# A change to a kernel

A Trainium2 kernel in raw Bass. Each change is traced through the code before it is run; then its result is given, and at the end why.

## The inputs

From the reference program:

~~~python
D_MODEL = 1024
BATCH = 1
SEQ = 256
DEPTH = 2
GRID_W = 64
CTX_LEN = 256
N_MIXERS = 3
MOD_CHUNKS = 6
NORM_EPS = 1e-6
SGU_CHUNK = 128
SGU_WIDTH = 2 * D_MODEL
SGU_GROUPS = 8
SGU_GROUP_DIM = SGU_WIDTH // SGU_GROUPS
POOL_WINDOWS = (2, 4, 8, 16)
POOL_WIDTH = D_MODEL
POOL_GROUPS = len(POOL_WINDOWS)
POOL_GROUP_DIM = POOL_WIDTH // POOL_GROUPS
HEAD_DIM = 128
N_Q_HEADS = D_MODEL // HEAD_DIM
N_KV_HEADS = 2
Q_PER_KV = N_Q_HEADS // N_KV_HEADS
AXIS_DIM = HEAD_DIM // 2
ROPE_THETA = 10000.0
ATTN_BLOCK = 128
PEER_HEADS = 8
PEER_KEYS = 128
PEER_EXPERTS = PEER_KEYS * PEER_KEYS
PEER_TOPK = 16
PEER_QDIM = 256
PEER_HALF = PEER_QDIM // 2
PEER_CHUNK = 128
kernel_name = 'hybrid_diffusion_sgu_pool_gqa_peer'
_drawn_inputs = setup_inputs
def setup_inputs(seed: int = 0) -> dict:
    key = jax.random.key(seed)
    ks = iter(jax.random.split(key, 32))
    def nrm(shape, scale):
        return jax.random.normal(next(ks), shape, jnp.float32) * scale
    d = D_MODEL
    n_sgu = len(range(0, DEPTH, N_MIXERS))
    n_pool = len(range(1, DEPTH, N_MIXERS))
    n_attn = len(range(2, DEPTH, N_MIXERS))
    qkv_w = (N_Q_HEADS + 2 * N_KV_HEADS) * HEAD_DIM
    return {
        'x': nrm((BATCH, SEQ, d), 1.0),
        'c': nrm((BATCH, d), 1.0),
        'ctx': nrm((BATCH, CTX_LEN, d), 1.0),
        'c_ctx': nrm((d,), 1.0),
        'ada_w': nrm((DEPTH, d, MOD_CHUNKS * d), 0.5 * d ** -0.5),
        'ada_b': nrm((DEPTH, MOD_CHUNKS * d), 0.02),
        'norm1_g': 1.0 + nrm((DEPTH, d), 0.05),
        'norm2_g': 1.0 + nrm((DEPTH, d), 0.05),
        'sgu_w_in': nrm((n_sgu, d, 2 * SGU_WIDTH), d ** -0.5),
        'sgu_v_gain': 1.0 + nrm((n_sgu, SGU_WIDTH), 0.05),
        'sgu_w_s': nrm((n_sgu, SGU_GROUPS, SGU_CHUNK, SGU_CHUNK), SGU_CHUNK ** -0.5),
        'sgu_b_s': 1.0 + nrm((n_sgu, SGU_GROUPS, SGU_CHUNK), 0.05),
        'sgu_w_out': nrm((n_sgu, SGU_WIDTH, d), SGU_WIDTH ** -0.5),
        'pool_w_in': nrm((n_pool, d, POOL_WIDTH), d ** -0.5),
        'pool_w_grp': nrm((n_pool, POOL_GROUPS, POOL_GROUP_DIM, POOL_GROUP_DIM), POOL_GROUP_DIM ** -0.5),
        'pool_scale': 1.0 + nrm((n_pool, POOL_WIDTH), 0.05),
        'pool_w_out': nrm((n_pool, POOL_WIDTH, d), POOL_WIDTH ** -0.5),
        'attn_w_qkv': nrm((n_attn, d, qkv_w), d ** -0.5),
        'attn_q_gain': 1.0 + nrm((n_attn, HEAD_DIM), 0.05),
        'attn_k_gain': 1.0 + nrm((n_attn, HEAD_DIM), 0.05),
        'attn_w_o': nrm((n_attn, N_Q_HEADS * HEAD_DIM, d), (N_Q_HEADS * HEAD_DIM) ** -0.5),
        'peer_w_q': nrm((DEPTH, d, PEER_HEADS * PEER_QDIM), d ** -0.5),
        'peer_k1': nrm((DEPTH, PEER_HEADS, PEER_KEYS, PEER_HALF), PEER_HALF ** -0.5),
        'peer_k2': nrm((DEPTH, PEER_HEADS, PEER_KEYS, PEER_HALF), PEER_HALF ** -0.5),
        'peer_u': nrm((DEPTH, PEER_EXPERTS, d), d ** -0.5),
        'peer_v': nrm((DEPTH, PEER_EXPERTS, d), PEER_HEADS ** -0.5),
        'final_gain': 1.0 + nrm((d,), 0.05),
    }
def setup_inputs(seed=0):
    import zlib
    import numpy as np
    out = dict(_drawn_inputs(seed))
    spreads = {}
    factors = {'norm2_g': 2.966, 'sgu_v_gain': 4.01, 'sgu_b_s': 4.168, 'pool_scale': 4.04}
    for name, (base, spread) in spreads.items():
        noise = np.random.default_rng([zlib.crc32(name.encode()), seed]).standard_normal(out[name].shape)
        drawn = base * np.exp(spread * noise) if base else spread * noise
        out[name] = __import__('jax').numpy.asarray(drawn.astype(out[name].dtype))
    for name, factor in factors.items():
        out[name] = (out[name] * factor).astype(out[name].dtype)
    return out
~~~

## The kernel

This version passes the check below. Parts that the changes do not touch are left out, as marked.

~~~python
from contextlib import ExitStack
import concourse.bass as bass
import numpy as np
from concourse import mybir
P = 128
D = 1024
KT = D // P
T = 256
TT = T // P
LAYERS = 2
CHUNKS = 6
EPS = 1e-6
# ... lines 13 to 22 left out
RAW = 4
BANKS = 4
HALF = 512
BAND = KEYS // 2
# ... lines 27 to 32 left out
BASE = {}
TOTAL = 0
for _name, _layer, _tiles in STREAM:
    BASE[_name, _layer] = TOTAL
    TOTAL += _tiles
def build(nc, xt_d, c_d, ada_d, adab_d, n1_d, n2_d, fg_d, w_in_d, vg_d, ws_d, bs_d, w_out_d, p_in_d, p_grp_d,
# ... lines 39 to 42 left out
    ds = bass.ds
    stream_dram = {("w_v", 0): w_in_d[SGU_FT:2 * SGU_FT], ("w_u", 0): w_in_d[0:SGU_FT], ("w_out", 0): w_out_d,
                   ("p_in", 1): p_in_d, ("p_out", 1): p_out_d}
    for layer in range(LAYERS):
# ... lines 47 to 50 left out
    with ctx:
        def sb(name, shape, dt=fp32, at=None):
            return (at or ctx).enter_context(nc.sbuf_tensor(name, shape, dt))
        def sem(name):
            return ctx.enter_context(nc.semaphore(name))
        XT = sb("XT", [P, KT, T])
        with ExitStack() as one:
            raw = [sb(f"raw{s}", [P, KT * P], at=one) for s in range(RAW)]
        wL = [sb(f"wL{s}", [P, KT * P], f32r) for s in range(RAW)]
        wH = [sb(f"wH{s}", [P, KT * P], f32r) for s in range(RAW)]
# ... lines 61 to 92 left out
        mean_w = sb("mean_w", [P, P])
# ... lines 94 to 102 left out
        with ExitStack() as mix:
            UV = sb("UV", [P, 32, T], at=mix)
# ... lines 105 to 107 left out
            sq = sb("sq", [P, KT, T], at=mix)
# ... lines 109 to 134 left out
            S = sb("S", [P, TT, 2 * HEADS, KEYS], at=tk)
# ... lines 136 to 147 left out
            R = sb("R", [P, EXP_TILES, T], at=rr)
# ... lines 149 to 151 left out
        ring = [ctx.enter_context(nc.psum_tensor(f"ring{b}", [P, 512], fp32)) for b in range(BANKS)]
        O = [ctx.enter_context(nc.psum_tensor(f"O{b}", [P, 512], fp32)) for b in range(2)]
        O23 = ctx.enter_context(nc.psum_tensor("O23", [P, D], fp32))
        O += [O23[:, 0:HALF], O23[:, HALF:]]
        s_first = sem("s_first")
        s_bias = sem("s_bias")
        s_x = sem("s_x")
# ... lines 159 to 164 left out
        s_front = [sem(f"s_front{x}") for x in range(16)]
        s_half = sem("s_half")
        s_hl = sem("s_hl")
        s_sum = sem("s_sum")
        s_query = sem("s_query")
        s_query_sum = sem("s_query_sum")
        s_acc = sem("s_acc")
        s_row = sem("s_row")
        s_cond = sem("s_cond")
        s_filled = sem("s_filled")
        s_shift = sem("s_shift")
        s_raw = [sem(f"s_raw{x}") for x in range(RAW)]
        s_h = sem("s_h")
        s_l0 = sem("s_l0")
        s_l1 = sem("s_l1")
        s_low = sem("s_low")
        s_low_p = sem("s_low_p")
        s_pe = sem("s_pe")
        s_bank_a = sem("s_bank_a")
        s_bank_v = sem("s_bank_v")
        s_res = sem("s_res")
        s_sq = sem("s_sq")
        s_ms = sem("s_ms")
        s_tot = sem("s_tot")
        s_std = sem("s_std")
        s_inv = sem("s_inv")
        s_rstd = sem("s_rstd")
        s_first_l = sem("s_first_l")
        s_unit = sem("s_unit")
        s_fraw = [sem(f"s_fraw{x}") for x in range(9)]
        s_gain = sem("s_gain")
        s_rooted = sem("s_rooted")
        s_xn = sem("s_xn")
        s_hf = sem("s_hf")
        s_hH = sem("s_hH")
        s_hin = sem("s_hin")
        s_vc = sem("s_vc")
        s_ssq = sem("s_ssq")
        s_vstd = sem("s_vstd")
        s_vn = sem("s_vn")
        s_mixed = sem("s_mixed")
        s_sv = sem("s_sv")
        s_gf = sem("s_gf")
        s_gH = sem("s_gH")
        s_gL = sem("s_gL")
        s_sc = sem("s_sc")
        s_scc = sem("s_scc")
# ... lines 212 to 230 left out
        def pool_bank(n):
            return (O[0], O[1], O[2], O[3], ring[2], ring[3], O[0], O[1])[n]
        def gate_bank(g, tt):
            return (ring[0], ring[1], ring[2], ring[3], O[0], O[1], O[2], O[3])[2 * g + tt]
        def score_bank(b, tt):
            return O[2 * (b % 2) + tt]
        def wide_before(layer, t):
            return layer * WIDE_TILES + t - NARROW
        def modcol(layer, chunk, j=0, n=KT):
            at = (layer * CHUNKS + chunk) * KT + j
            return mod[:, at:at + n]
        wsn = sq[:, :, :].rearrange("p a b -> p (a b)").rearrange("p (c n) -> p c n", c=TT)
# ... lines 243 to 261 left out
        FRONT_RAW = range(3, 12)
        def raw_count(t):
            skipped = sum(x % RAW == t % RAW for x in FRONT_RAW)
            return 16 * (t // RAW + 1) - (16 * skipped if t >= FRONT_RAW.stop else 0)
        BLOCK_TILES = 4 * BLOCK_GROUPS
        V_LO, V_HI = BAND, 124
# ... lines 268 to 271 left out
        SEARCH = BAND
        NARROW = 4
        WIDE_TILES = EXP_TILES - NARROW
        STEP_US = [1.71 + 1.32 * (n == 10) for n in range(23)]
        STEP_US += [2.38 + 1.5 * (n % 4 == 0) for n in range(16)] + [2.34, 2.34, 0.6, 2.9, 2.6] + [1.81, 2.5, 1.22] * 8 + [2.8]
        SUM_US, TILE_US, FIRST_SUM_US = 0.42, 2.84, 13.0
        SUMS_AFTER = {}
        clock, tile = 0.0, NARROW
        for n, us in enumerate(STEP_US):
            clock += us
            while tile < BAND - 4 and FIRST_SUM_US + (tile - NARROW) * TILE_US <= clock:
                SUMS_AFTER.setdefault(n, []).append(tile)
                clock, tile = clock + SUM_US, tile + 1
        SUMS_REST = range(tile, BAND)
        GATE_UNIT = 2.0 ** 14
        HALVES = (0, BASE["p_in", 1] - BASE["u", 0])
        BY_POOL = (BASE["u", 0], BASE["u", 1] - SEARCH)
        WHOLE = (BASE["u", 0] + SEARCH, BASE["u", 1] + SEARCH - (BASE["p_in", 1] - BASE["u", 0] - SEARCH))
        @block.sync
        def _(sp):
            def load(src, base, i, s, first=False):
                if not first:
                    sp.wait_ge(s_pe, 4 * i + (base + s - 3))
                tile = src[s] if first else src[ds(4 * i + s, 1)]
                sp.dma_start(raw[s % RAW][:, :], tile).then_inc(s_raw[s % RAW], 16)
            def load_early(m):
                if m >= ADA_FRONT + 4:
                    sp.wait_ge(s_acc, m - 6 + 1)
                sp.dma_start(ada_m[gate_slot(m)][:, :], ada_d[m]).then_inc(s_gates[gate_slot(m)], 16)
            def load_ada(place, m):
                sp.wait_ge(s_acc, m - len(place) + 1)
                sp.dma_start(place[m % len(place)][:, :], ada_d[m]).then_inc(s_ada[m % 4], 16)
            def load_front(n):
                sp.dma_start(ada_f[n][:, :], ada_d[n // 2 + (KT, 0)[n % 2]]).then_inc(s_front[n], 16)
            def load_gate(t):
                if t in FRONT_RAW:
                    if t == FRONT_RAW[-1]:
                        sp.wait_ge(s_acc, 1)
                    sp.dma_start(front_raw[t - 3][:, :], stream_dram["w_v", 0][t]).then_inc(s_fraw[t - 3], 16)
                else:
                    if t >= RAW:
                        sp.wait_ge(s_pe, t - RAW + 1)
                    sp.dma_start(raw[t % RAW][:, :], stream_dram["w_v", 0][t]).then_inc(s_raw[t % RAW], 16)
            def load_ada_v(x, k):
                sp.wait_ge(s_acc, KT * x + (ADA_V0 + k - 3))
                sp.dma_start(ada_v[k % 4][:, :], ada_d[ds(KT * x + (ADA_V0 + k), 1)]).then_inc(s_ada[k % 4], 16)
            sp.dma_start(csT[:, :], c_d).then_inc(s_first, 16)
            sp.dma_start(XT[:, :, :], xt_d).then_inc(s_x, 16)
            for g in range(4):
                if g == 0:
                    load_gate(0)
                load_front(4 * g)
                load_front(4 * g + 1)
                load_gate(3 * g + (g == 0))
                load_front(4 * g + 2)
                load_front(4 * g + 3)
                if g:
                    load_gate(3 * g + 1)
                load_gate(3 * g + 2)
            for dst, src in small_loads:
                sp.dma_start(dst, src).then_inc(s_small, 16)
            m = ADA_FRONT
            for t in range(BLOCK_TILES, 16):
                if t == BLOCK_TILES:
                    load_early(m)
                    m += 1
                if t < BLOCK_TILES + 3:
                    load_early(m)
                    m += 1
                load_gate(t)
            for t in range(2):
                load_early(m)
                m += 1
            for t in range(16):
                load(stream_dram["w_u", 0], W_U, t // 4, t % 4)
# ... lines 347 to 349 left out
            for t in range(16):
                load(stream_dram["w_out", 0], W_OUT, t // 4, t % 4)
# ... lines 352 to 354 left out
            for name, layer, tiles in STREAM[3:]:
                src, base = stream_dram[name, layer], BASE[name, layer]
                done = 0
                if name == "w_q":
                    for s in range(4):
                        load(src, base, 0, s)
                    if layer == 0:
                        sp.wait_ge(s_acc, ADA_U0)
                        sp.dma_start(keys[:, 0], k1_d[0]).then_inc(s_keys, 16)
                        sp.dma_start(keys[:, 1], k2_d[0]).then_inc(s_keys, 16)
                        sp.wait_ge(s_mixed, SGU_FT)
                    else:
                        sp.wait_ge(s_pooled, PG)
                    sp.wait_ge(s_raw[0], raw_count(base))
                    sp.dma_start(spare[:, :], src[4]).then_inc(s_raw[0], 16)
                    for s in range(1, 4):
                        load(src, base, 1, s)
                    done = 8
                if name == "u":
                    with sp.Fori(0, BAND // 4) as i:
                        for s in range(4):
                            load(src, base, i, s)
                    for k in range(KT):
                        for s in range(4):
                            load(src, base, BAND // 4 + k, s)
                        if k == 0:
                            sp.wait_ge(s_sel, layer + 1)
                        load_ada(ada_u, ADA_U[layer] + k)
                    done = BAND + 4 * KT
                if (name, layer) == ("v", 0):
                    with sp.Fori(0, V_LO // 4) as i:
                        for s in range(4):
                            load(src, base, i, s)
                    with sp.Fori(0, (V_HI - V_LO) // 12) as x:
                        for s in range(12):
                            load(src, base, 3 * x + V_LO // 4, s)
                            if s in ADA_SLOTS:
                                load_ada_v(x, ADA_SLOTS.index(s))
                    done = V_HI
                with sp.Fori(done // 4, tiles // 4) as i:
                    for s in range(4):
                        load(src, base, i, s)
            for p in range(4):
                sp.wait_ge(s_hf, p + 1)
                sp.dma_start(out_d[:, 2 * p:2 * p + 2, :], hf[:, 2 * p:2 * p + 2, :]).then_inc(s_out, 16)
            sp.wait_ge(s_out, 64)
        @block.gpsimd
        def _(pool):
            pool.memset(ident[:, :], 0.0).then_inc(s_const, 1)
            pool.memset(mean_w[:, :], 1.0 / D).then_inc(s_const, 1)
            pool.memset(eps[:, :], EPS).then_inc(s_const, 1)
            pool.iota(iota[:, :], [[1, KEYS]], base=0, channel_multiplier=0,
                      allow_small_or_imprecise_dtypes=True).then_inc(s_const, 1)
            pool.wait_ge(s_const, 4)
            pool.affine_select(out=ident[:, :], in_=ident[:, :], compare_op=ALU.not_equal, fill=1.0, base=0,
                               pattern=[[-1, P]], channel_multiplier=1).then_inc(s_const, 1)
            def low_second(base, i, s, n=1, place=None):
                pool.wait_ge(s_h, 4 * i + (base + s + 1))
                nc.gpsimd.tensor_tensor(wL[s % RAW][:, HALF:], (place or raw[s % RAW])[:, HALF:],
                                        wH[s % RAW][:, HALF:].bitcast(fp32), ALU.subtract).then_inc(s_l1, n)
            def low_early(s, n=1):
                pool.wait_ge(s_h, W_OUT + s + 1)
                for at in range(0, D, 2 * P):
                    ins = nc.gpsimd.tensor_tensor(wL[s][:, at:at + 2 * P], raw[s][:, at:at + 2 * P],
                                                  wH[s][:, at:at + 2 * P].bitcast(fp32), ALU.subtract)
                ins.then_inc(s_l1, n)
            def low_out(i, s, n=1):
                pool.wait_ge(s_h, 4 * i + (W_OUT + s + 1))
                nc.gpsimd.tensor_tensor(wL[s][:, :], raw[s][:, :], wH[s][:, :].bitcast(fp32), ALU.subtract).then_inc(s_l1, n)
            def front_low(t):
                pool.wait_ge(s_h, t + 1)
                for at in (0, HALF):
                    src = front_raw[t - 3] if t in FRONT_RAW else raw[t % RAW]
                    nc.gpsimd.tensor_tensor(wL[t % RAW][:, at:at + HALF], src[:, at:at + HALF],
                                            wH[t % RAW][:, at:at + HALF].bitcast(fp32), ALU.subtract).then_inc(s_first_l, 1)
            def low_whole(base, i, s):
                pool.wait_ge(s_h, 4 * i + (base + s + 1))
                nc.gpsimd.tensor_tensor(wL[s % RAW][:, :], raw[s % RAW][:, :], wH[s % RAW][:, :].bitcast(fp32),
# ... lines 433 to 464 left out
        def _(act):
            def split_high(base, i, s, place=None):
                act.wait_ge(s_raw[s % RAW], 16 * i + raw_count(base + s))
                nc.scalar.activation(wH[s % RAW][:, :], (place or raw[s % RAW])[:, :], ACT.Copy).then_inc(s_h, 1)
            def ahead(base, i, s):
                split_high(base, i, s + 3)
            def square(j):
                return nc.scalar.activation(sq[:, j, :], XT[:, j, :], ACT.Square).then_inc(s_sq, 1)
            def root(n):
                for tt in range(TT):
                    act.wait_ge(s_ms, TT * n + tt + 1)
                    nc.scalar.activation(std[:, tt:tt + 1], O[tt][:, 0:1], ACT.Sqrt, bias=eps[:, :]).then_inc(s_std, 1)
            def high_h(n, k):
                act.wait_ge(s_xn, KT * n + k + 1)
                nc.scalar.activation(hH[:, k, :], sq[:, k, :], ACT.Identity,
                                     bias=modcol(n // 2, 3 * (n % 2), k, 1)).then_inc(s_hH, 1)
            def norm(n):
                root(n)
                if n % 2:
                    split_high(BASE["w_q", n // 2], 0, 2)
                if n < NORMS - 1:
                    for k in range(KT):
                        high_h(n, k)
            def gated_high(f, count):
                act.wait_ge(s_gf, count)
                nc.scalar.activation(gH[:, f, :], UV[:, SGU_FT + f, :], ACT.Copy).then_inc(s_gH, 1)
            def warm():
                nc.scalar.activation(tick[:, 6:7], eps[:, :], ACT.Gelu)
            def warm_root():
                nc.scalar.activation(tick[:, 6:7], eps[:, :], ACT.Sqrt)
            for dst, src in bias_loads:
                act.dma_start(dst, src).then_inc(s_bias, 16)
            act.wait_ge(s_first, 16)
            nc.scalar.activation(csT[:, :], csT[:, :], ACT.Silu).then_inc(s_silu, 1)
            act.wait_ge(s_const, 5)
            warm_root()
            act.wait_ge(s_x, 16)
            for j in range(KT):
                square(j)
            split_high(W_V, 0, 0)
            root(0)
            def front_h(k):
                act.wait_ge(s_acc, 2 * k + 1)
                nc.scalar.activation(gs[:, 0, k:k + 1], modcol(0, 1, k, 1), ACT.Identity, scale=n1[:, k:k + 1],
                                     bias=adab[:, KT + k:KT + k + 1]).then_inc(s_gain, 1)
                act.wait_ge(s_rooted, k + 1)
                act.wait_ge(s_gain, 2 * k + 1)
                nc.scalar.activation(sq[:, k, :], sq[:, k, :], ACT.Copy, scale=gs[:, 0, k:k + 1]).then_inc(s_xn, 1)
                act.wait_ge(s_acc, 2 * k + 2)
                nc.scalar.activation(modcol(0, 0, k, 1), modcol(0, 0, k, 1), ACT.Identity,
                                     bias=adab[:, k:k + 1]).then_inc(s_gain, 1)
                act.wait_ge(s_gain, 2 * k + 2)
                high_h(0, k)
            def front_high(t):
                if t in FRONT_RAW:
                    act.wait_ge(s_fraw[t - 3], 16)
                    if t >= RAW:
                        act.wait_ge(s_pe, t - RAW + 1)
                    nc.scalar.activation(wH[t % RAW][:, :], front_raw[t - 3][:, :], ACT.Copy).then_inc(s_h, 1)
                else:
                    split_high(W_V, 0, t)
# ... lines 526 to 534 left out
            for x in range(2):
                nc.scalar.activation(cond[:, x * HALF:x * HALF + HALF], O[2 + x][:, :], ACT.Copy).then_inc(s_cond, 1)
            warm()
            for layer in range(LAYERS):
                if layer == 0:
# ... lines 540 to 544 left out
                    def tokens_squared(g):
                        for c in range(TT):
                            act.wait_ge(s_bank_a, 4 + 4 * g + 2 * c + 2)
                            nc.scalar.activation((sq, hf)[c][:, 2 * g:2 * g + 2, :].rearrange("p a b -> p (a b)"),
# ... lines 549 to 577 left out
                    for x in range(2):
                        nc.scalar.activation(O[2 + x][:, :], cond[:, x * HALF:x * HALF + HALF], ACT.Copy).then_inc(s_filled, 1)
# ... lines 580 to 652 left out
                def experts(lo, hi):
                    with act.Fori(lo // 4, hi // 4) as i:
                        for s in range(4):
                            ahead(BASE["u", layer], i, s)
                            act.wait_ge(s_pe, 4 * i + (BASE["u", layer] + s + 1))
                            nc.scalar.activation(R[:, ds(4 * i + s, 1), :], ring[s][:, 0:T], ACT.Gelu)\
                                .then_inc(s_bank_a, 1)
                def gelu(i, s):
                    row = R[:, ds(4 * i + (BAND + s), 1), :]
                    nc.scalar.activation(row, row, ACT.Gelu).then_inc(s_bank_a, 1)
                def search_experts(lo, hi, first=False):
                    with act.Fori(lo // 4, hi // 4) as i:
                        for s in range(4):
# ... lines 666 to 668 left out
                            if not first or s == 3:
                                row = R[:, ds(4 * i + (s - 3), 1), :]
                                nc.scalar.activation(row, row, ACT.Gelu).then_inc(s_bank_a, 1)
                            act.wait_ge(s_pe, 4 * i + (BASE["u", layer] + s + 1))
                            nc.scalar.activation(R[:, ds(4 * i + s, 1), :], ring[s][:, T:2 * T], ACT.Copy)\
# ... lines 674 to 694 left out
                def wide_experts(lo, hi):
                    with act.Fori(lo // 4, hi // 4) as i:
                        for s in range(4):
# ... lines 698 to 701 left out
                            nc.scalar.activation(R[:, ds(4 * i + (BAND + s), 1), :], ring[s][:, T:2 * T], ACT.Copy)\
# ... lines 703 to 709 left out
                def split_gated(i, s, first=False):
                    if not first:
                        act.wait_ge(s_pe, 4 * i + (BASE["v", layer] + s - 3))
                    nc.scalar.activation(gateH[s % 4][:, :], R[:, ds(4 * i + s, 1), :].rearrange("p a t -> p (a t)"),
# ... lines 714 to 751 left out
                for tt in range(TT):
                    nc.scalar.activation(otok[:, tt, 0:512], O[2 * tt][:, :], ACT.Copy).then_inc(s_oc_a, 1)
                act.wait_ge(s_pe, base + EXP_TILES)
                nc.scalar.activation(otok[:, 1, 512:1024], O[3][:, :], ACT.Copy).then_inc(s_oc_a, 1)
# ... lines 756 to 762 left out
        def _(dve):
            steps = [0]
            def step(ins):
                steps[0] += 1
                ins.then_inc(s_vstep, 1)
# ... lines 768 to 770 left out
            def low_first(base, i, s, n=1, place=None):
                width = D if base < W_OUT and base + 4 * i + s < W_OUT else HALF
                dve.wait_ge(s_h, 4 * i + (base + s + 1))
                nc.vector.tensor_tensor(wL[s % RAW][:, 0:width], (place or raw[s % RAW])[:, 0:width],
                                        wH[s % RAW][:, 0:width].bitcast(fp32), ALU.subtract).then_inc(s_l0, n)
            def front_low(t):
                dve.wait_ge(s_h, t + 1)
                nc.vector.tensor_tensor(wL[t % RAW][:, :], raw[t % RAW][:, :], wH[t % RAW][:, :].bitcast(fp32),
                                        ALU.subtract).then_inc(s_l0, 4)
            def low_tile(base, i, s):
                dve.wait_ge(s_h, 4 * i + (base + s + 1))
                nc.vector.tensor_tensor(wL[s % RAW][:, :], raw[s % RAW][:, :], wH[s % RAW][:, :].bitcast(fp32),
                                        ALU.subtract).then_inc(s_low, 1)
# ... lines 784 to 803 left out
            def modulations(lo_chunk, hi_chunk, norms, unit=None):
                lo, hi = lo_chunk * KT, hi_chunk * KT
                dve.wait_ge(s_acc, hi)
                last = step(nc.vector.tensor_tensor(mod[:, lo:hi], mod[:, lo:hi], adab[:, lo:hi], ALU.add))
# ... lines 808 to 810 left out
                for m in norms:
                    gain = (n1, n2)[m % 2]
                    last = step(nc.vector.scalar_tensor_tensor(gs[:, m, :], modcol(m // 2, 3 * (m % 2) + 1), 1.0,
                                                               gain[:, m // 2 * KT:m // 2 * KT + KT], ALU.add, ALU.mult))
                after(last)
            def inverse_root(n):
                dve.wait_ge(s_std, TT * (n + 1))
                nc.vector.reciprocal(inv[:, :], std[:, :]).then_inc(s_inv, 1)
            def scaled(n, k):
                nc.vector.scalar_tensor_tensor(sq[:, k, :], XT[:, k, :], gs[:, n, k:k + 1], O[2][:, 0:T], ALU.mult,
                                               ALU.mult).then_inc(s_xn, 1)
            def low_h(n, k):
                dve.wait_ge(s_hH, KT * n + k + 1)
                nc.vector.scalar_tensor_tensor(hL[:, k, :], sq[:, k, :], modcol(n // 2, 3 * (n % 2), k, 1),
                                               hH[:, k, :].bitcast(fp32), ALU.add, ALU.subtract).then_inc(s_hin, 1)
            def norm(n):
                inverse_root(n)
                dve.wait_ge(s_rstd, n + 1)
                if n == NORMS - 1:
                    for k in range(KT):
                        ins = nc.vector.scalar_tensor_tensor(hf[:, k, :], XT[:, k, :], fg[:, k:k + 1], O[2][:, 0:T], ALU.mult,
                                                             ALU.mult)
                        if k % 2:
                            ins.then_inc(s_hf, 1)
# ... lines 835 to 845 left out
            def add_square(n, j):
                total = O[1][:, T:2 * T]
                if j < 2:
                    return
                dve.wait_ge(s_sq, KT * n + j)
                if j == 2:
                    after(step(nc.vector.tensor_tensor(total, sq[:, 0, :], sq[:, 1, :], ALU.add)))
                elif j < KT - 1:
                    after(step(nc.vector.tensor_tensor(total, total, sq[:, j - 1, :], ALU.add)))
                else:
                    nc.vector.tensor_tensor(sq[:, KT - 2, :], total, sq[:, KT - 2, :], ALU.add).then_inc(s_tot, 1)
            def residual(layer, chunk, j, bank, half=0):
                return nc.vector.scalar_tensor_tensor(XT[:, j, :], bank[:, half * T:half * T + T],
                                                      modcol(layer, chunk, j, 1), XT[:, j, :], ALU.mult, ALU.add)
            dve.wait_ge(s_const, 5)
            nc.vector.tensor_copy(iota_b[:, :], iota[:, :])
            def window(x):
                return vtok[:, 1, x * T:x * T + T]
            def window_ready(g):
                def ends(row):
                    return row.rearrange("p (b e) -> p b e", e=PAD)[:, 0:T // PAD:T // PAD - 1, :]
                place, hi_t, lo_t = window(0), ends(window(1)), ends(window(2))
                if g == PG - 1:
                    step(nc.vector.tensor_scalar(place[:, 0:P], iota_b[:, :], 0.0, None, ALU.add))
                    after(step(nc.vector.tensor_scalar(place[:, P:T], iota_b[:, :], float(P), None, ALU.add)))
                half = float(1 << g)
                after(steps[0])
                step(nc.vector.memset(window(3 + g), 0.5 / half))
                step(nc.vector.tensor_scalar(hi_t, ends(place), half, float(T), ALU.add, ALU.min))
                after(step(nc.vector.tensor_scalar(lo_t, ends(place), -half, 0.0, ALU.add, ALU.max)))
                after(step(nc.vector.tensor_tensor(hi_t, hi_t, lo_t, ALU.subtract)))
                step(nc.vector.reciprocal(ends(window(3 + g)), hi_t))
            nc.vector.memset(tick[:, 1:2], 0.0).then_inc(s_bank_v, 4)
            nc.vector.memset(tick[:, 2:3], 0.0).then_inc(s_bank_a, 4)
            dve.wait_ge(s_bias, BIAS)
            nc.vector.scalar_tensor_tensor(adab[:, KT:2 * KT], adab[:, KT:2 * KT], 1.0, n1[:, 0:KT], ALU.add, ALU.mult)\
                .then_inc(s_unit, 1)
            dve.wait_ge(s_row, 2)
            def rooted(k):
                nc.vector.tensor_tensor(sq[:, k, :], XT[:, k, :], O[1][:, 0:T], ALU.mult).then_inc(s_rooted, 1)
            ada_front(0)
            ada_front(1)
            inverse_root(0)
            dve.wait_ge(s_x, 16)
            dve.wait_ge(s_rstd, 1)
            rooted(0)
            rooted(1)
            ada_front(2)
            low_h(0, 0)
            ada_front(3)
            for k in (2, 3, 4):
                rooted(k)
            low_h(0, 1)
            ada_front(4)
            for k in (5, 6, 7):
                rooted(k)
            ada_front(5)
            for k in range(3, KT):
                low_h(0, k - 1)
                ada_front(2 * k)
                ada_front(2 * k + 1)
            low_h(0, KT - 1)
            dve.wait_ge(s_cond, 2)
            m = ADA_FRONT
            for t in range(BLOCK_TILES, 16):
                front_low(t)
                ada_early(m)
                m += 1
            low_first(W_U, 0, 0)
            low_first(W_U, 0, 1)
            for layer in range(LAYERS):
                if layer == 0:
                    def gate_tile(f):
                        dve.wait_ge(s_mixed, f + 1)
                        g = f // (SGU_FT // SGU_G)
                        nc.vector.scalar_tensor_tensor(
                            hf[:, f % 8, :].rearrange("p (c t) -> p c t", c=TT),
                            O[f % 4][:, 0:T].rearrange("p (c t) -> p c t", c=TT), vg[:, f:f + 1],
                            bs[:, g:g + 1, :].to_broadcast([P, TT, P]), ALU.mult, ALU.add).then_inc(s_sv, 1)
# ... lines 925 to 933 left out
                    for t in range(16):
# ... lines 935 to 939 left out
                        if t == 0:
                            dve.wait_ge(s_vc, 8)
                            nc.vector.tensor_reduce(ssum[:, :], ssq[:, :].rearrange("p (c f) -> p c f", c=TT), AX.X,
                                                    ALU.add).then_inc(s_ssq, 1)
# ... lines 944 to 980 left out
                else:
# ... lines 982 to 992 left out
                    def pool(j):
# ... lines 994 to 996 left out
                        after(step(nc.vector.tensor_tensor(lev[0][:, :, 1:W - 1], z2[:, :, 0:W - 2], z2[:, :, 1:W - 1],
                                                           ALU.add)))
                        lo, hi, cur = 1, W - 1, 0
                        for m in range(1, g + 1):
                            r = 1 << (m - 1)
                            lo, hi = lo + r, hi - r
                            after(step(nc.vector.tensor_tensor(lev[1 - cur][:, :, lo:hi], lev[cur][:, :, lo - r:hi - r],
                                                               lev[cur][:, :, lo + r:hi + r], ALU.add)))
# ... lines 1005 to 1009 left out
                    def low_both(t):
# ... lines 1011 to 1014 left out
                        nc.vector.tensor_tensor(wL[s][:, HALF:], raw[s][:, HALF:], wH[s][:, HALF:].bitcast(fp32),
# ... lines 1016 to 1062 left out
                def query_sum(t):
                    dve.wait_ge(s_query, QUERY_WIDE * layer + t - QUERY_NARROW + 1)
                    nc.vector.tensor_tensor(UV[:, t, :], ring[t % 4][:, 0:T], UV[:, t, :], ALU.add).then_inc(s_query_sum, 1)
# ... lines 1066 to 1076 left out
                def topk_step(n):
# ... lines 1078 to 1081 left out
                    elif n < 39:
                        tt, h = (n - 23) // 8, (n - 23) % 8
                        some = HEADS // 2
                        if h % some == 0:
                            after(steps[0])
                            v = top_v[:, tt, :, :].rearrange("p (h s) k -> p h s k", s=2)[:, h:h + some]
                            after(step(nc.vector.tensor_tensor(
                                C[:, h:h + some, :].rearrange("p h (a b) -> p h a b", a=TOPK),
                                v[:, :, 0, :, None].to_broadcast([P, some, TOPK, TOPK]),
                                v[:, :, 1, None, :].to_broadcast([P, some, TOPK, TOPK]), ALU.add)))
# ... lines 1092 to 1112 left out
                    elif n < 68:
# ... lines 1114 to 1126 left out
                        else:
                            after(step(nc.vector.tensor_reduce(sel[:, side, tt, hh * half:hh * half + half], M[:, :, :],
                                                               AX.X, ALU.add)))
                    else:
                        dve.wait_ge(s_exp, layer + 1)
                        b = best[:, :, :, :].rearrange("p t h k -> p (t h) k")
                        after(step(nc.vector.tensor_reduce(zsum[:, :], b, AX.X, ALU.add)))
# ... lines 1134 to 1137 left out
                def keys_of_tokens(i, x, side, n):
                    at = selK[:, side, ds(2 * GRP * i + GRP * x, GRP), :]
# ... lines 1140 to 1150 left out
                def times_gates(i, x, band):
                    dve.wait_ge(s_eq, 2 * i + ((2 * layer + band) * NGRP + x + 1))
                    gates = selG[:, ds(2 * GRP * i + GRP * x, GRP), :, :]
# ... lines 1154 to 1157 left out
                def multiply(i, x, band):
                    dve.wait_ge(s_grid, 2 * i + ((2 * layer + band) * NGRP + x + 1))
                    r = R[:, band * BAND:(band + 1) * BAND, ds(2 * GRP * i + GRP * x, GRP)]
                    nc.vector.tensor_tensor(r, (O, ring)[band][x][:, :].rearrange("p (t n) -> p n t", t=GRP), r,
# ... lines 1162 to 1185 left out
                def search_sum(t):
                    dve.wait_ge(s_hl, wide_before(layer, t + 1))
                    nc.vector.tensor_tensor(R[:, t, :], ring[t % 4][:, 0:T], R[:, t, :], ALU.add).then_inc(s_sum, 1)
# ... lines 1189 to 1194 left out
                for t in SUMS_REST:
                    search_sum(t)
                    if t == 59:
# ... lines 1198 to 1200 left out
                        for a in range(2):
                            step(nc.vector.tensor_copy(selK[:, a, :, :], twice(O[a][:, 0:T])))
                        after(step(nc.vector.tensor_scalar(selG[:, :, 0, :], twice(O[2][:, 0:T]), GATE_UNIT, None, ALU.mult)))
                        after(step(nc.vector.scalar_tensor_tensor(gate_rest[:, :], O[2][:, 0:T], GATE_UNIT, selG[:, :, 0, 0],
# ... lines 1205 to 1208 left out
                def low_gated(i, s):
                    dve.wait_ge(s_gH2, 4 * i + (layer * EXP_TILES + s + 1))
                    gated = ds(4 * i + s, 1)
# ... lines 1212 to 1214 left out
                def whole_sum(i, s):
                    dve.wait_ge(s_hl, 4 * i + wide_before(layer, BAND + s + 1))
                    row = R[:, ds(4 * i + (BAND + s), 1), :].rearrange("p a t -> p (a t)")
                    nc.vector.tensor_tensor(row, ring[s % 4][:, 0:T], row, ALU.add).then_inc(s_sum, 1)
# ... lines 1219 to 1273 left out
                if layer == 0:
                    for x in range(5):
                        for s in range(12):
                            ahead_gated(3 * x + V_LO // 4 + s // 4, s % 4)
# ... lines 1278 to 1293 left out
                nc.vector.tensor_copy(otok[:, 0, 512:1024], O[1][:, :]).then_inc(s_oc_v, 1)
# ... lines 1295 to 1300 left out
        def _(pe):
            mm = nc.tensor.matmul
            def tile_product(base, i, s, bank, xH, xL, k0=0, first=True, last=True, pairs=None, whole=None, by_pool=None):
                if whole is not None:
                    pe.wait_ge(s_low, 4 * i + (base - WHOLE[whole] + s + 1))
                if by_pool is not None:
                    pe.wait_ge(s_low_p, 4 * i + (base - BY_POOL[by_pool] + s + 1))
                for k in range(KT):
# ... lines 1309 to 1314 left out
                    a, b = wH[s % RAW][:, k * P:k * P + P], wL[s % RAW][:, k * P:k * P + P]
                    mm(bank[:, 0:T], a, xH[:, k0 + k, :], start=(first and k == 0), stop=False)
                    mm(bank[:, 0:T], a, xL[:, k0 + k, :], start=False, stop=False)
                    ins = mm(bank[:, 0:T], b, xH[:, k0 + k, :], start=False, stop=(last and k == KT - 1))
                ins.then_inc(s_pe, 1)
            def first_tiles(base, n, emptied, before, count):
                def high(t, k):
                    mm(ring[t][:, 0:T], wH[t][:, k * P:k * P + P], hH[:, k, :], start=(k == 0), stop=False)
                    mm(ring[t][:, 0:T], wL[t][:, k * P:k * P + P], hH[:, k, :], start=False, stop=False)
                def low(t, k):
                    ins = mm(ring[t][:, 0:T], wH[t][:, k * P:k * P + P], hL[:, k, :], start=False, stop=(k == KT - 1))
                    if k == KT - 1:
                        ins.then_inc(s_pe, 1)
# ... lines 1328 to 1350 left out
            def gate_block(g, s, kk):
# ... lines 1352 to 1359 left out
                high = wH[n % RAW][:, kk * HALF:kk * HALF + HALF]
                low = wL[n % RAW][:, kk * HALF:kk * HALF + HALF]
                for tt in range(TT):
                    a = hH[:, k, tt * P:tt * P + P]
                    mm(gate_bank(g, tt)[:, :], a, high, start=(k == 0), stop=False)
                    mm(gate_bank(g, tt)[:, :], a, low, start=False, stop=False)
                if g == 0:
                    pe.wait_ge(s_hin, k + 1)
                for tt in range(TT):
                    ins = mm(gate_bank(g, tt)[:, :], hL[:, k, tt * P:tt * P + P], high, start=False, stop=(k == KT - 1))
                if kk:
                    ins.then_inc(s_pe, 1)
# ... lines 1372 to 1378 left out
            def mean(n, j):
                first = KT - 2 if n % 2 else 0
                if n % 2 and j == first:
                    pe.wait_ge(s_tot, n // 2 + 1)
                else:
                    pe.wait_ge(s_sq, KT * n + j + 1)
                for tt in range(TT):
                    ins = mm(O[tt][:, 0:P], sq[:, j, tt * P:tt * P + P], mean_w[:, :], start=(j == first), stop=(j == KT - 1))
                    if j == KT - 1:
                        ins.then_inc(s_ms, 1)
            def spread(n, bank=None):
                pe.wait_ge(s_inv, n + 1)
                for tt in range(TT):
                    ins = mm((O[2] if bank is None else bank)[:, tt * P:tt * P + P], inv[:, tt:tt + 1].to_broadcast([P, P]), ident[:, :],
                             start=True, stop=True)
                ins.then_inc(s_rstd, 1)
            def keep_clock(n, bank=None):
                for _ in range(n):
                    mm((ring[3] if bank is None else bank)[:, 0:P], mean_w[:, :], ident[:, :], start=True, stop=True)
            def mix_tile(f):
# ... lines 1399 to 1402 left out
                for c in range(TT):
                    ins = mm(O[f % 4][:, c * P:c * P + P], vtok[:, c, f * P:f * P + P],
                             wsn[:, c, f // (SGU_FT // SGU_G) * P:f // (SGU_FT // SGU_G) * P + P], start=True, stop=True)
                ins.then_inc(s_mixed, 1)
            def group_product(n):
# ... lines 1408 to 1414 left out
                for kk in range(2):
                    at, k = (2 * f + kk) * P, f // 2 * 2 + kk
                    ins = mm(pool_bank(n)[:, 0:T], wg[:, at:at + P], vtok[:, 0, k * T:k * T + T],
                             start=(kk == 0), stop=(kk == 1))
                ins.then_inc(s_pg, 1)
            def scores(layer, j):
                if layer == 0 and j == 0:
                    pe.wait_ge(s_keys, 32)
                if j < QUERY_NARROW:
                    pe.wait_ge(s_bank_a, 4 + ACT_EVACS + ACT_PER_LAYER * layer + j + 1)
                else:
                    pe.wait_ge(s_query_sum, QUERY_WIDE * layer + j - QUERY_NARROW + 1)
                b = j // 4
                if b > 1 and j % 4 == 0:
                    pe.wait_ge(s_scc, 8 * layer + 2 * (b - 1))
                for tt in range(TT):
                    ins = mm(score_bank(b, tt)[:, j % 4 * P:j % 4 * P + P], UV[:, j, tt * P:tt * P + P],
                             keys[:, j % 2, j // 2, :], start=True, stop=True)
                    if j % 4 == 3:
                        ins.then_inc(s_sc, 1)
            pe.wait_ge(s_const, 5)
            pe.wait_ge(s_silu, 1)
            for k in range(KT):
                ins = mm(O[2 + k // 4][:, k % 4 * P:k % 4 * P + P], csT[:, k:k + 1].to_broadcast([P, P]), ident[:, :],
                         start=True, stop=True)
                if k % 4 == 3:
                    ins.then_inc(s_row, 1)
            keep_clock(6)
            for j in range(KT):
                mean(0, j)
            keep_clock(6)
            spread(0, O[1])
            keep_clock(8, ring[2])
            for layer in range(LAYERS):
                if layer == 0:
                    for s in range(4):
                        gate_block(0, s, 0)
                        if s == 0:
                            gate_block(1, s, 0)
                        gate_block(0, s, 1)
                        if s:
                            gate_block(1, s, 0)
                        gate_block(1, s, 1)
                        if s == 0:
                            pe.wait_ge(s_rooted, KT)
                        gate_block(2, s, 0)
                        gate_block(2, s, 1)
                    pe.wait_ge(s_acc, ADA_FRONT)
                    pe.wait_ge(s_cond, 2)
                    for s in range(4):
                        gate_block(3, s, 0)
                        gate_block(3, s, 1)
                    for t in range(16):
                        pe.wait_ge(s_bank_a, (6, 8, 10, 12)[t] if t < 4 else 16 + t + 1)
# ... lines 1469 to 1482 left out
                else:
# ... lines 1484 to 1486 left out
                    def out_blocks(j, lo, hi):
                        for k in range(lo, hi):
# ... lines 1489 to 1492 left out
                            a, b = wH[j % RAW][:, k * P:k * P + P], wL[j % RAW][:, k * P:k * P + P]
                            mm(ring[j % 4][:, 0:T], a, gH[:, k, :], start=(k == 0), stop=False)
                            mm(ring[j % 4][:, 0:T], a, gL[:, k, :], start=False, stop=False)
                            ins = mm(ring[j % 4][:, 0:T], b, gH[:, k, :], start=False, stop=(k == KT - 1))
                        if hi == KT:
                            ins.then_inc(s_pe, 1)
# ... lines 1499 to 1525 left out
                keep_clock(4, O[3])
                mean(n, KT - 2)
                mean(n, KT - 1)
                keep_clock(4, O[3])
                spread(n)
                keep_clock(5)
# ... lines 1532 to 1537 left out
                def query_product(i, s):
                    base, bank = BASE["w_q", layer], ring[s]
                    pe.wait_ge(s_l0, base - HALVES[layer] + 4 * i + s + 1)
                    for k in range(KT):
                        mm(bank[:, :], wH[s][:, k * P:k * P + P], hX[:, k, :, :].rearrange("p two t -> p (two t)"),
                           start=(k == 0), stop=False)
                    for k in range(KT):
                        if k == 4:
                            pe.wait_ge(s_l1, base - HALVES[layer] + 4 * i + s + 1)
                        ins = mm(bank[:, 0:T], wL[s][:, k * P:k * P + P], hH[:, k, :], start=False, stop=(k == KT - 1))
                    ins.then_inc(s_pe, 1)
# ... lines 1549 to 1557 left out
                def grids(i, x, band):
                    pe.wait_ge(s_one, 2 * i + ((2 * layer + band) * NGRP + x + 1))
                    for t in range(GRP):
                        grid = (O, ring)[band][x][:, t * BAND:(t + 1) * BAND]
                        for part in range(2):
                            ins = mm(grid, oneB[x][:, t, :], oneA[x][:, t, part, :], start=(part == 0), stop=(part == 1))
                    ins.then_inc(s_grid, 1)
                def wide_product(base, i, s, bank, lows, made):
                    pe.wait_ge(lows, 4 * i + (base - made + s + 1))
                    for k in range(KT):
                        mm(bank[:, :], wH[s][:, k * P:k * P + P], hX[:, k, :, :].rearrange("p two t -> p (two t)"),
                           start=(k == 0), stop=False)
                    for k in range(KT):
                        ins = mm(bank[:, 0:T], wL[s][:, k * P:k * P + P], hH[:, k, :], start=False, stop=(k == KT - 1))
                    ins.then_inc(s_pe, 1)
# ... lines 1573 to 1583 left out
                for a in range(3):
                    for tt in range(TT):
                        ins = nc.tensor.transpose(O[a][:, tt * P:tt * P + P], sel[:, a, tt, :], ident[:, :])
                ins.then_inc(s_selT, 1)
# ... lines 1588 to 1595 left out
                def banded(i, first=False, last=False):
                    for s in range(4):
                        pe.wait_ge(s_sum, 4 * i + (wide_before(layer, BAND + s) - 3))
                        wide_product(BASE["u", layer] + BAND, i, s, ring[s], s_low, WHOLE[layer])
# ... lines 1600 to 1605 left out
                def values(i, s, first=False, last=False):
                    pe.wait_ge(s_gL2, 4 * i + (layer * EXP_TILES + s + 1))
                    pe.wait_ge(s_low, 4 * i + (base - WHOLE[layer] + s + 1))
                    for half in range(2):
                        high = wH[s][:, half * HALF:half * HALF + HALF]
                        low = wL[s][:, half * HALF:half * HALF + HALF]
                        for tt in range(TT):
                            o = O[2 * tt + half]
                            a = gateH[s][:, tt * P:tt * P + P]
                            b = gateL[s][:, tt * P:tt * P + P]
                            mm(o[:, :], a, high, start=first, stop=False)
                            mm(o[:, :], a, low, start=False, stop=False)
                            ins = mm(o[:, :], b, high, start=False, stop=last)
                        if last and half == 0:
                            ins.then_inc(s_half, 1)
                    ins.then_inc(s_pe, 1)
# ... lines 1622 to 1640 left out
                for j in range(KT):
# ... lines 1642 to 1646 left out
                    for tt in range(TT):
                        ins = nc.tensor.transpose(ring[j // 2][:, (j % 2) * T + tt * P:(j % 2) * T + tt * P + P],
                                                  otok[:, tt, j * P:j * P + P], ident[:, :])
                    if j % 2:
                        ins.then_inc(s_ot, 1)
                for j in range(KT):
                    mean(2 * layer + 2, j)
                if layer == 0:
                    keep_clock(4, O[3])
                spread(2 * layer + 2)
                if layer == 0:
                    keep_clock(6, O[3])
# ... lines 1659 to 1704 left out
~~~

## The check

Each version is built for the chip and then run in the instruction-level simulator with its race detector on. The run must end, and the outputs must be finite and agree with the reference within bounds. A version can fail by a data race, a semaphore race, a deadlock, NaN or inf, wrong values, a read of memory that it has not written, or a refusal by the build. The simulator fills memory that was never written with NaN and refuses most reads of bytes that still belong to an earlier tile.

## Change 1, to the kernel above

~~~diff
--- before.py
+++ after.py
@@ -294,6 +294,9 @@
                     sp.wait_ge(s_pe, 4 * i + (base + s - 3))
                 tile = src[s] if first else src[ds(4 * i + s, 1)]
                 sp.dma_start(raw[s % RAW][:, :], tile).then_inc(s_raw[s % RAW], 16)
+            def load_value(src, layer, i, s):
+                sp.wait_ge(s_low, 4 * i + (BASE["v", layer] - WHOLE[layer] + s - 3))
+                sp.dma_start(raw[s % RAW][:, :], src[ds(4 * i + s, 1)]).then_inc(s_raw[s % RAW], 16)
             def load_early(m):
                 if m >= ADA_FRONT + 4:
                     sp.wait_ge(s_acc, m - 6 + 1)
@@ -384,16 +387,19 @@
                 if (name, layer) == ("v", 0):
                     with sp.Fori(0, V_LO // 4) as i:
                         for s in range(4):
-                            load(src, base, i, s)
+                            load_value(src, 0, i, s)
                     with sp.Fori(0, (V_HI - V_LO) // 12) as x:
                         for s in range(12):
-                            load(src, base, 3 * x + V_LO // 4, s)
+                            load_value(src, 0, 3 * x + V_LO // 4, s)
                             if s in ADA_SLOTS:
                                 load_ada_v(x, ADA_SLOTS.index(s))
                     done = V_HI
                 with sp.Fori(done // 4, tiles // 4) as i:
                     for s in range(4):
-                        load(src, base, i, s)
+                        if name == "v":
+                            load_value(src, layer, i, s)
+                        else:
+                            load(src, base, i, s)
             for p in range(4):
                 sp.wait_ge(s_hf, p + 1)
                 sp.dma_start(out_d[:, 2 * p:2 * p + 2, :], hf[:, 2 * p:2 * p + 2, :]).then_inc(s_out, 16)
~~~

### Trace

1. The diff, hunk by hunk.
   - Hunk 1 adds `load_value(src, layer, i, s)` on the sync queue. It waits on `s_low` instead of `s_pe`, then fills `raw[s % RAW]` and increments `s_raw[s % RAW]` by 16.
   - Hunk 2 uses it for all layer-0 "v" loads of tiles 0 to 123 (`V_LO` = BAND = 64, `V_HI` = 124). The other branch of the last loop uses it for tiles 124 to 127 and for all of layer 1's "v". `load` stays for every other stream that used it.

2. Do the new wait values match the counter? `WHOLE[0]` is `BASE["u", 0] + SEARCH`, with SEARCH = 64. With 128 "u" tiles, `BASE["v", 0] - WHOLE[0]` = 64.
   - v tile 0 (i=0, s=0) waits for 61, the low part of u tile 124.
   - v tile 4 waits for 65, v tile 0's low part.
   - v tile 66 (i=16, s=2) waits for 127, v tile 62's.
   - v tile 127 waits for 188, v tile 123's.
   - Layer 1 starts at 256 - 3 = 253 by `WHOLE[1]`, the same relation.
   `values` waits on the same counter at `4 * i + (base - WHOLE[layer] + s + 1)`. So the load of tile g now waits for the subtraction of tile g-4, while the old wait was for the PE to finish tile g-4.

3. Does `s_raw` stay unambiguous? The subtraction of tile g-4 waits on `s_h`, which follows ACT's wait on `s_raw` for g-4. One transfer per slot is in flight, so 16 per load still identifies it.

4. Can the new wait stall for ever? The low part of g-4 comes before the matmuls of g-4, so the condition is met no later than the old one. No cycle appears.

5. Who else uses the bytes of `raw[s]`? As raw's own readers, ACT's `split_high` reads them first, and `low_tile` reads them before incrementing `s_low`. Both are finished at the new wait. The allocation has to be checked too, however:
   `with ExitStack() as one:` / `raw = [sb(f"raw{s}", [P, KT * P], at=one) for s in range(RAW)]`
   The stack `one` closes right after this line, so the space of `raw` is released. The very next allocation is `wL = [sb(f"wL{s}", [P, KT * P], f32r) for s in range(RAW)]`: four tiles of 1024 four-byte elements, 4096 bytes a partition each, the same as `raw`. With scoped allocation, `wL0..3` take the addresses that `raw0..3` left.

6. Does the rest of the code agree with that overlay? `low_tile` writes `wL[s % RAW][:, :]` from `raw[s % RAW][:, :]` minus `wH`, same slot and same columns, which is legal in place. `low_first` and `low_second` split by equal column halves. The front tiles point the same way: loads into `front_raw` carry no `s_pe` wait, while ordinary `raw` loads from t = 4 on wait `s_pe` at `t - RAW + 1`. This is one buffer with two names: raw data before the subtraction, low part after it.

7. What does the new load then overwrite? In `values` the PE waits for `s_low` of tile g-4, then reads `low = wL[s][:, half * HALF:half * HALF + HALF]` in `mm(o[:, :], a, low, ...)` over both halves, and increments `s_pe` at the end. That `s_low` value is also at least what the DMA of tile g waits for. For v tile 4: the PE's tile 0 needs `s_low` >= 65, and the load of v tile 4 needs 65. The same increment releases both. The DMA writes slot 0 while the matmuls read it, and nothing orders them. The Trainium skill states that DMA ports and engine ports on SBUF are separate and the engines synchronise only by semaphores, so nothing in the hardware serialises this.

8. Could another wait of the sync queue close it? `load_ada_v` waits on `s_acc`, only at some slots; the first 64 v tiles have no wait but the new one. No line gives the PE's completion of tile g-4.

9. The other buffer, `wH`: `split_high` of tile g waits only on `s_raw`. It used to inherit the PE's completion through the load. `split_gated` waits on `s_pe`, but its place relative to `ahead` in the value loop is left out. No verdict rests on it.

10. Weighing: counts, `s_raw` and progress hold. The overwrite of the shared `raw`/`wL` bytes during PE reads is unordered on every pass from the first v tiles; wrong values could follow, but the race detector would meet the unordered pair first. The forecast is a data race.

Verdict before the run: it fails with a data race (chance of passing: 4 in 100).

### Result

The version failed with a data race.

~~~text
RaceCondition: Single-core race (core 0)
WRITE(raw0) without proper synchronization with prior op READ(wL0) which is PE instruction #3864, but this WRITE is only synchronized with PE instructions through #3855. The current op is SDMA packets on HWDGE queue of SP (qSPDynamicHW) engines 0,1,2,3,4,5,6,7,8,9,10,11,12,13,14,15 (#250 on engine 0).
Prior Instruction I-9943 :  PE Matmult out=[dt.float32@ring0_set:[[512, 128], [1, 256]]] in=[dt.float32r@hX_set:[[4096, 128], [1, 256]], dt.float32r@wL0_set:[[1024, 128], [1, 128]]] start_tensor_calc=False stop_tensor_calc=False tile_size=(128, 128) tile_position=(0, 0) 
Current Instruction I-461 :  SP DMACopy out=[dt.float32@raw0_set:[[1024, 128], [1, 1024]], R64[SP_bcreg0_lo:SP_bcreg0_hi]] in=[dt.float32@in_v_set:R[SP_tmp_459][[1024, 128], [1, 1024]], R64[SP_bcreg0_lo:SP_bcreg0_hi]] queue=qSPDynamicHW mode=Copy oob_is_err=True cce_op=AluOpType.bypass single_packet=False ant_dge_precooked=True  update:S[s_raw0]+=16
~~~

## Why change 1 failed

Another version passed the same check. Against the failing version (the hunks that bear on the fault; 5 others are left out):

~~~diff
--- before.py
+++ after.py
@@ -294,9 +296,6 @@
                     sp.wait_ge(s_pe, 4 * i + (base + s - 3))
                 tile = src[s] if first else src[ds(4 * i + s, 1)]
                 sp.dma_start(raw[s % RAW][:, :], tile).then_inc(s_raw[s % RAW], 16)
-            def load_value(src, layer, i, s):
-                sp.wait_ge(s_low, 4 * i + (BASE["v", layer] - WHOLE[layer] + s - 3))
-                sp.dma_start(raw[s % RAW][:, :], src[ds(4 * i + s, 1)]).then_inc(s_raw[s % RAW], 16)
             def load_early(m):
                 if m >= ADA_FRONT + 4:
                     sp.wait_ge(s_acc, m - 6 + 1)
@@ -387,19 +387,16 @@
                 if (name, layer) == ("v", 0):
                     with sp.Fori(0, V_LO // 4) as i:
                         for s in range(4):
-                            load_value(src, 0, i, s)
+                            load(src, base, i, s)
                     with sp.Fori(0, (V_HI - V_LO) // 12) as x:
                         for s in range(12):
-                            load_value(src, 0, 3 * x + V_LO // 4, s)
+                            load(src, base, 3 * x + V_LO // 4, s)
                             if s in ADA_SLOTS:
                                 load_ada_v(x, ADA_SLOTS.index(s))
                     done = V_HI
                 with sp.Fori(done // 4, tiles // 4) as i:
                     for s in range(4):
-                        if name == "v":
-                            load_value(src, layer, i, s)
-                        else:
-                            load(src, base, i, s)
+                        load(src, base, i, s)
             for p in range(4):
                 sp.wait_ge(s_hf, p + 1)
                 sp.dma_start(out_d[:, 2 * p:2 * p + 2, :], hf[:, 2 * p:2 * p + 2, :]).then_inc(s_out, 16)
~~~

The rule comes from the code and the message. `raw` is opened on the stack `one`, which closes at once, so `wL{s}` takes the bytes of `raw{s}`; the message confirms this by setting WRITE(raw0) against READ(wL0). The load into `raw[s]` must therefore follow the PE's last read of `wL[s]`. `load_value` waits on `s_low`, which counts finished subtractions, that is, filled `wL` tiles, not tiles the PE has used.

For v tile 0 the wait is 64 - 3 = 61, the low part of u tile 124. That increment is also what `wide_product` needs before it starts that tile. The sync queue's last PE wait was for u tile 123, at the load of u tile 127. The read named goes to ring0 with `wL0` and `hX`, so it is likely the ninth matmul of u tile 124, the first low product after eight high ones: #3864 against #3855.

The second hunk shown brings back `load(src, base, i, s)`, whose `sp.wait_ge(s_pe, 4 * i + (base + s - 3))` demands that the PE has finished the tile four back; the first removes `load_value`. This cures the fault.

A chip would be harmed too: by the Trainium skill, engines and DMA synchronise only through semaphores, so incoming raw weights can replace the low parts during the matmuls. Not run on a chip.

The trace in hindsight. The forecast was right. Step 5 decided it, finding `raw` and `wL` on the same bytes, and step 7 drew the missing order. Step 7's example is v tile 4 against `values`; the message's pair lies one slot round earlier, v tile 0 against u tile 124, for which step 2 already had the right value, 61.

Step 7, "The same increment releases both", is false: `values` also waits on `s_gL2`, so 65 alone does not release the PE. Step 6 is inexact on `low_first`: its `width` is `D`, the whole tile, for tiles before `W_OUT`, and a half only from there on. The overlay does not depend on it.

Recounted and correct: 61, 65, 127, 188 and 253 in step 2.

The result settles the overlay, which steps 5 and 6 inferred from scoping. Step 9's doubt about `wH` rested on left-out lines and stays open.

To carry over. When a change moves a buffer's reload from the consumer's semaphore to a producer's, check which other names share those bytes, and that the new count is reached only after the last reader under every name, including at the first reload after the previous stream.
